# A change to a kernel

A Trainium2 kernel in Tile for eight cores. Each change is traced through the code before it is run; then its result is given, and at the end why.

## The inputs

From the reference program:

~~~python
D_MODEL = 1024
BATCH = 1
SEQ = 128
DEPTH = 2
DEC_BATCH = 1
DEC_SEQ = 128
PAST_LEN = 128
GRID_W = 64
N_MIXERS = 2
N_ATTN_LAYERS = (DEPTH + N_MIXERS - 1) // N_MIXERS
N_CONV_LAYERS = DEPTH // N_MIXERS
N_HEADS = 8
HEAD_DIM = 64
V_DIM = 2 * HEAD_DIM
ROPE_THETA = 10000.0
Q_BLOCK = 128
CONV_WIDTH = 31
N_EXPERTS = 16
N_GROUPS = 4
EXPERTS_PER_GROUP = N_EXPERTS // N_GROUPS
TOP_K = 2
D_EXPERT = 512
EPS = 1e-6
kernel_name = 'hybrid_diffattn_conformer_moe_prefix_dit_step'
~~~

The reference program's inputs, by name, type and shape, before any split over the cores:

~~~text
x_prompt: bfloat16 [1, 128, 1024]
x_sample: bfloat16 [1, 128, 1024]
cache_k: bfloat16 [1, 1, 128, 8, 128]
cache_v: bfloat16 [1, 1, 128, 8, 128]
c: bfloat16 [1, 1024]
c_ctx: bfloat16 [1024]
norm1_g: bfloat16 [2, 1024]
norm2_g: bfloat16 [2, 1024]
ada_w: bfloat16 [2, 1024, 6144]
ada_b: bfloat16 [2, 6144]
attn_w_qkv: bfloat16 [1, 1024, 3072]
attn_w_o: bfloat16 [1, 1024, 1024]
attn_lambda_q1: bfloat16 [1, 64]
attn_lambda_k1: bfloat16 [1, 64]
attn_lambda_q2: bfloat16 [1, 64]
attn_lambda_k2: bfloat16 [1, 64]
attn_subln_g: bfloat16 [1, 128]
conv_w_pw1: bfloat16 [1, 1024, 2048]
conv_b_pw1: bfloat16 [1, 2048]
conv_w_dw: bfloat16 [1, 31, 1024]
conv_b_dw: bfloat16 [1, 1024]
conv_ln_g: bfloat16 [1, 1024]
conv_ln_b: bfloat16 [1, 1024]
conv_w_pw2: bfloat16 [1, 1024, 1024]
conv_b_pw2: bfloat16 [1, 1024]
router_w: bfloat16 [1024, 16]
router_bias: bfloat16 [16]
moe_w_gate: bfloat16 [2, 16, 1024, 512]
moe_w_up: bfloat16 [2, 16, 1024, 512]
moe_w_down: bfloat16 [2, 16, 512, 1024]
final_norm_g: bfloat16 [1024]
~~~

## The kernel

This version passes the check below. Parts that the changes do not touch are left out, as marked.

~~~python
import math
import numpy as np
import concourse.bass as bass
import ml_dtypes
from concourse import mybir
ALL = ("core_a", "core_b", "hbm")
RG = [list(range(8))]
BF = mybir.dt.bfloat16
F32 = mybir.dt.float32
ACT = mybir.ActivationFunctionType
ALU = mybir.AluOpType
AX = mybir.AxisListType
EPS = 1e-6
def input_shard_spec():
    return {
        "x_prompt": (None, ALL, None),
        "x_sample": (None, ALL, None),
        "cache_k": (None, None, None, ALL, None),
        "cache_v": (None, None, None, ALL, None),
        "ada_w": (None, None, ALL),
        "ada_b": (None, ALL),
        "conv_w_dw": (None, None, ALL),
# ... lines 23 to 27 left out
def _rope_consts():
    t = np.arange(128)
    row, col = (t // 64).astype(np.float32), (t % 64).astype(np.float32)
# ... lines 31 to 33 left out
    C = np.zeros((128, 128), np.float32)
    S = np.zeros((128, 128), np.float32)
    R = np.zeros((128, 128), np.float32)
# ... lines 37 to 39 left out
        S[d] = sin[:, ax, f]
# ... lines 41 to 45 left out
def _bcast(ap, shape):
    return ap.broadcast_to(shape)
def kernel(tc, ins, outs):
# ... lines 49 to 56 left out
    thr_np = np.broadcast_to(np.tile(thr.reshape(1, 16), (1, 4)), (32, 64)).copy()
# ... lines 58 to 69 left out
    with es:
        W = es.enter_context(tc.sbuf_pool(name="W", bufs=1))
        P = es.enter_context(tc.sbuf_pool(name="P", bufs=1))
        PS = es.enter_context(tc.psum_pool(name="PS", bufs=2))
        def ps_misc(shape, dt, name):
            return PS.tile(shape, dt, name=name, tag="misc", bufs=2)
        def ps_gu(shape, dt, name):
            return PS.tile(shape, dt, name=name, tag="gu", bufs=3)
        def ps_y(shape, dt, name):
            return PS.tile(shape, dt, name=name, tag="y", bufs=2)
        SYNC = mybir.DependencyInfo(mybir.DependencyClass.Sync, mybir.DependencyReason.DATA)
        NOSYNC = mybir.DependencyInfo(mybir.DependencyClass.NoSync, mybir.DependencyReason.DATA)
        bulk_q = []
        gates = []
        def gate(inst):
            gates.append(inst)
        def bulk(dst, src, depth=3):
            d = nc.sync.dma_start(out=dst, in_=src)
            if not bulk_q:
                for f in (first[0], first[2], first[4]):
                    tc.add_manual_dep(d.ins, f.ins.name, NOSYNC, reason="order")
            if bulk_q:
                tc.add_manual_dep(d.ins, bulk_q[-1].ins.name, NOSYNC, reason="order")
            if len(bulk_q) >= depth:
                tc.add_manual_dep(d.ins, bulk_q[-depth].ins.name, SYNC, reason="depth")
            while gates:
                tc.add_manual_dep(d.ins, gates.pop().ins.name, SYNC, reason="gate")
            bulk_q.append(d)
        x_nat = P.tile([32, 1024], BF, name="x_nat", tag="nat")
        cond_r = P.tile([16, 128], BF, name="cond_r")
        cb = P.tile([128, 160], BF, name="cb")
        first = [
            nc.sync.dma_start(out=x_nat[0:16, :], in_=ins["x_prompt"][0]),
            nc.scalar.dma_start(out=x_nat[16:32, :], in_=ins["x_sample"][0]),
            nc.sync.dma_start(out=cb[:], in_=cb_d[:, :]),
            nc.scalar.dma_start(out=cond_r[0:8, :], in_=ins["c_ctx"][:].rearrange("(k p) -> k p", p=128)),
            nc.sync.dma_start(out=cond_r[8:16, :], in_=ins["c"][0].rearrange("(k p) -> k p", p=128)),
        ]
        ident = cb[:, 0:128]
        cf = P.tile([128, 512], F32, name="cf")
        Ct, St, rotT = cf[:, 0:128], cf[:, 128:256], cf[:, 256:384]
        thr_t, tmc = cf[0:32, 416:480], cf[0:32, 480:512]
        tri = cb[0:32, 128:160]
        VA = P.tile([45, 128], BF, name="VA")
        VB = P.tile([66, 128], BF, name="VB")
        vrow = {}
        off = [0, 45]
        def vload(t, name, src, n, eng=nc.sync):
            V = (VA, VB)[t]
            base = (0, 45)[t]
            eng.dma_start(out=V[off[t] - base : off[t] - base + n, :], in_=src)
            vrow[name] = off[t]
            off[t] += n
        vload(0, "ada_b", ins["ada_b"][:, :].rearrange("l (j p) -> (l j) p", p=128), 12, nc.scalar)
        vload(0, "n1g", ins["norm1_g"][:, :].rearrange("l (k p) -> (l k) p", p=128), 16, nc.scalar)
        vload(0, "n2g", ins["norm2_g"][:, :].rearrange("l (k p) -> (l k) p", p=128), 16, nc.scalar)
        vload(0, "subln", ins["attn_subln_g"][:, :], 1, nc.scalar)
        ada = [W.tile([128, 8, 768], BF, name=f"ada{l}", tag=f"ada{l}") for l in range(2)]
        adav = [ins["ada_w"][l].rearrange("(k p) n -> p k n", p=128) for l in range(2)]
        for k in range(0, 8, 2):
            bulk(ada[0][:, k : k + 2, :], adav[0][:, k : k + 2, :], depth=8)
        wqkv = W.tile([128, 8, 3, 128], BF, name="wqkv", tag="wqkv")
        qkvv = ins["attn_w_qkv"][0].rearrange("(k p) (c n) -> p k c n", p=128, c=3)
        def load_qkv(c):
            for h in range(2):
                bulk(wqkv[:, 4 * h : 4 * h + 4, c, :], qkvv[:, 4 * h : 4 * h + 4, c, bass.ds(pid * 128, 128)])
        load_qkv(0)
        load_qkv(1)
        ck = P.tile([128, 128], BF, name="ck")
        cv = P.tile([128, 128], BF, name="cv")
        lamr = P.tile([1, 256], BF, name="lamr")
        def load_sq(w, src, ks=range(8)):
            v = src.rearrange("(k p) n -> p k n", p=128)
            for k in ks:
                bulk(w[:, k, :], v[:, k, :])
        wg, wu, wd = {}, {}, {}
        def load_gu(l, e):
            tg = "A" if (l, e) in ((0, 0), (1, 1)) else f"{l}{e}"
            wg[l, e] = W.tile([128, 8, 512], BF, name=f"wg{l}{e}", tag="wg" + tg)
            wu[l, e] = W.tile([128, 8, 512], BF, name=f"wu{l}{e}", tag="wu" + tg)
            gv = ins["moe_w_gate"][l, e].rearrange("(k p) n -> p k n", p=128)
            uv = ins["moe_w_up"][l, e].rearrange("(k p) n -> p k n", p=128)
            for w, v in ((wg[l, e], gv), (wu[l, e], uv)):
                for k in range(0, 8, 2):
                    bulk(w[:, k : k + 2, :], v[:, k : k + 2, :])
        def load_d(l, e):
            tg = "A" if (l, e) in ((0, 0), (1, 1)) else f"{l}{e}"
            wd[l, e] = W.tile([128, 4, 1024], BF, name=f"wd{l}{e}", tag="wd" + tg)
            dv = ins["moe_w_down"][l, e].rearrange("(k p) n -> p k n", p=128)
            for k in range(4):
                bulk(wd[l, e][:, k, :], dv[:, k, :])
        ones_d = P.tile([128, 128], BF, name="ones_d")
        nc.vector.memset(ones_d[:], 1.0 / 1024.0)
        ones_f = P.tile([1, 128], F32, name="ones_f")
        nc.vector.memset(ones_f[:], 1.0)
        mhalf = P.tile([128, 2], F32, name="mhalf")
        nc.vector.memset(mhalf[:], -0.5)
        ones32 = P.tile([32, 128], BF, name="ones32")
        nc.vector.memset(ones32[:], 0.5)
        ysbB = [P.tile([128, 1024], BF, name=f"ysbB{l}") for l in range(2)]
        for l in range(2):
            nc.gpsimd.memset(ysbB[l][:], 0.0)
        upad = P.tile([128, 2, 158], BF, name="upad")
        nc.vector.memset(upad[:], 0.0)
        def allgather(dst, src, pattern, stream):
            with tc.collective(replica_groups=RG, shared_outs=[dst], sems=1, stream=stream) as cc:
                (recv,) = cc.sems
                inc = cc.remote_dma_broadcast_einops(dst, src, remote_sem=recv, repeat=pattern)
                cc.wait_inc(recv, inc, acquire=[dst])
        def alltoall(dst, src, pattern, stream):
            with tc.collective(replica_groups=RG, shared_outs=[dst], sems=1, stream=stream) as cc:
                (recv,) = cc.sems
                inc = cc.remote_dma_broadcast_einops(dst, src, remote_sem=recv, rearrange=pattern)
                cc.wait_inc(recv, inc, acquire=[dst])
        def load_small():
            nc.sync.dma_start(out=ck[:], in_=ins["cache_k"][0, 0, :, 0, :])
            nc.sync.dma_start(out=cv[:], in_=ins["cache_v"][0, 0, :, 0, :])
            for i, n in enumerate(["attn_lambda_q1", "attn_lambda_q2", "attn_lambda_k1", "attn_lambda_k2"]):
                nc.sync.dma_start(out=lamr[:, 64 * i : 64 * i + 64], in_=ins[n][:, :])
        ps_c = ps_misc([128, 16], BF, "ps_c")
        nc.tensor.transpose(ps_c[:], cond_r[:], ident[0:16, 0:16])
        condf = P.tile([128, 8, 2], F32, name="condf")
        cth = P.tile([128, 8, 2], F32, name="cth")
# ... lines 193 to 195 left out
        condT = P.tile([128, 8, 2, 2], BF, name="condT")
        nc.vector.tensor_copy(out=condT[:, :, 0, :], in_=condf[:])
        nc.vector.tensor_tensor(out=condT[:, :, 1, :], in0=condf[:], in1=condT[:, :, 0, :], op=ALU.subtract)
        mods = []
        def modulation(l):
            ps = ps_misc([128, 6, 2, 2], F32, f"ps_mod{l}")
            for k in range(8):
                for j in range(6):
                    nc.tensor.matmul(
                        ps[:, j].rearrange("p c s -> p (c s)"), lhsT=ada[l][:, k, 128 * j : 128 * j + 128],
                        rhs=condT[:, k].rearrange("p c s -> p (c s)"), start=(k == 0 and j == 0), stop=(k == 7 and j == 5),
                    )
            own = P.tile([128, 6, 2], F32, name=f"mod_own{l}")
# ... lines 209 to 216 left out
            if l == 0:
                gate(own_i)
                load_qkv(2)
                load_small()
            al = P.tile([128, 8, 6, 2], F32, name=f"mod_all{l}")
# ... lines 222 to 224 left out
            for n, (gname, c) in enumerate([("n1g", 1), ("n2g", 4)]):
                A = P.tile([128, 8, 2], F32, name=f"modA{l}_{n}")
# ... lines 227 to 239 left out
        xT = P.tile([128, 8, 32], F32, name="xT0", tag="x", bufs=2)
        nc.vector.tensor_copy(out=xT[:], in_=ps_x[:])
        eye128 = P.tile([128, 128], F32, name="eye128")
        nc.gpsimd.tensor_copy(out=eye128[:], in_=ident)
        VT = P.tile([128, 111], F32, name="VT")
        def transpose_V(t):
            V, lo, n = ((VA, 0, 45), (VB, 45, 66))[t]
            ps_v = ps_misc([128, n], BF, f"ps_v{t}")
            nc.tensor.transpose(ps_v[:], V[:], ident[0:n, 0:n])
            nc.vector.tensor_copy(out=VT[:, lo : lo + n], in_=ps_v[:])
        eye_ms = P.tile([32, 32], F32, name="eye_ms")
        nc.vector.tensor_scalar(out=eye_ms[:], in0=ident[0:32, 0:32], scalar1=1.0 / 1024, scalar2=None, op0=ALU.mult)
        eye_f = P.tile([32, 32], F32, name="eye_f")
        nc.vector.tensor_copy(out=eye_f[:], in_=ident[0:32, 0:32])
        def rstd_tok(xt, tag):
            ps = ps_misc([32, 32], F32, "ps_ss" + tag)
            for k in range(8):
                nc.tensor.matmul(ps[:], lhsT=xt[:, k, :], rhs=xt[:, k, :], start=(k == 0), stop=(k == 7))
            junk = P.tile([32, 32], F32, name="junk" + tag, tag="junk")
            ms = P.tile([32, 1], F32, name="ms" + tag, tag="ms")
            nc.vector.scalar_tensor_tensor(
                out=junk[:], in0=ps[:], scalar=1024.0 * EPS, in1=eye_ms[:], op0=ALU.add, op1=ALU.mult,
                accum_out=ms[:],
            )
            rs = P.tile([32, 1], F32, name="rs" + tag, tag="rs_tok")
            nc.gpsimd.tensor_tensor(out=rs[:], in0=ms[:], in1=mhalf[0:32, 0:1], op=ALU.pow)
            return rs
        def rstd_T(xt, tag, rs=None):
            rs = rstd_tok(xt, tag) if rs is None else rs
            ps = ps_misc([128, 32], F32, "ps_rb" + tag)
            nc.tensor.matmul(ps[:], lhsT=rs[:].broadcast_to([32, 128]), rhs=eye_f[:], start=True, stop=True)
            return ps
        def b4(ap):
            return ap.unsqueeze(3).broadcast_to([128, 8, 2, 16])
        def v4(t):
            return t[:].rearrange("p k (s i) -> p k s i", s=2)
        def modulate_T(xt, A, B, tag):
            ps = rstd_T(xt, tag)
            t = P.tile([128, 8, 32], F32, name="ht" + tag, tag="ht")
            nc.vector.tensor_tensor(out=v4(t), in0=v4(xt), in1=b4(A), op=ALU.mult)
            t2 = P.tile([128, 8, 32], F32, name="xn" + tag, tag="xn")
            nc.vector.tensor_tensor(
                out=t2[:], in0=t[:], in1=ps[:].unsqueeze(1).broadcast_to([128, 8, 32]), op=ALU.mult
            )
            hb = P.tile([128, 8, 32], BF, name="hb" + tag, tag="hb", bufs=2)
            hb_i = nc.vector.tensor_tensor(out=v4(hb), in0=v4(t2), in1=b4(B), op=ALU.add)
            return t2, hb, hb_i
        ps_r0 = rstd_T(xT, "l0a")
        xr = P.tile([128, 8, 32], F32, name="xr", tag="xn")
# ... lines 289 to 293 left out
        M = mods[0]
        h1f = P.tile([128, 8, 32], F32, name="h1f", tag="ht")
        h1a = P.tile([128, 8, 32], F32, name="h1a", tag="rt")
        h1o = [P.tile([128, 8, 32], BF, name=f"h1o{p}") for p in range(2)]
        h1r = W.tile([128, 2, 8, 8, 32], BF, name="h1r", tag="wd10")
# ... lines 299 to 309 left out
        wo = W.tile([128, 8, 1024], BF, name="wo", tag="wo")
        load_sq(wo, ins["attn_w_o"][0])
        rw_b = P.tile([128, 8, 16], BF, name="rw_b")
        nc.sync.dma_start(out=rw_b[:], in_=ins["router_w"][:, :].rearrange("(k p) e -> p k e", p=128))
        rbias_b = P.tile([32, 16], BF, name="rbias_b")
# ... lines 315 to 330 left out
        with tc.issue_after(lo_i.ins):
            lprod = P.tile([1, 2, 64], F32, name="lprod")
# ... lines 333 to 335 left out
            lsum = P.tile([1, 2], F32, name="lsum")
            nc.vector.tensor_reduce(out=lsum[:], in_=lprod[:], axis=AX.X, op=ALU.add)
            lexp = P.tile([1, 2], F32, name="lexp")
            nc.scalar.activation(out=lexp[:], in_=lsum[:], func=ACT.Exp)
            nlam1 = P.tile([1, 1], F32, name="nlam1")
# ... lines 341 to 346 left out
            nlam = P.tile([128, 1], F32, name="nlam")
# ... lines 348 to 350 left out
            ckT = P.tile([128, 128], F32, name="ckT")
# ... lines 352 to 366 left out
        qk = P.tile([128, 2, 2, 128], F32, name="qk")
# ... lines 368 to 376 left out
        kv_nat = P.tile([128, 2, 128], BF, name="kv_nat")
        v_lat = P.tile([128, 128], BF, name="v_lat")
        vt = P.tile([128, 2, 8, 16], BF, name="vt")
        nc.scalar.copy(out=vt[:], in_=ps_vt[:].rearrange("p r s i -> p s r i"))
# ... lines 381 to 383 left out
        nc.scalar.copy(out=kv_nat[:, 1, :], in_=ps_vn[:, 0, :])
        nc.scalar.copy(out=v_lat[:], in_=ps_vn[:, 1, :])
        rc = P.tile([128, 2, 128], F32, name="rc", tag="ht")
# ... lines 387 to 389 left out
        rs = P.tile([128, 2, 128], F32, name="rs", tag="rt")
# ... lines 391 to 393 left out
        qkr = P.tile([128, 2, 128], F32, name="qkr", tag="xn")
        nc.vector.tensor_tensor(out=qkr[:], in0=rc[:], in1=rs[:], op=ALU.add)
        ps_s = [ps_y([128, 3, 128], F32, f"ps_s{m}") for m in range(2)]
        for m in range(2):
            sl = slice(64 * m, 64 * m + 64)
            nc.tensor.matmul(ps_s[m][:, 0, :], lhsT=qk[sl, 0, 0, :], rhs=qk[sl, 1, 0, :], start=True, stop=True)
            nc.tensor.matmul(ps_s[m][:, 1, :], lhsT=qkr[sl, 0, :], rhs=ckT[sl, :], start=True, stop=True)
            nc.tensor.matmul(ps_s[m][:, 2, :], lhsT=qkr[sl, 0, :], rhs=qkr[sl, 1, :], start=True, stop=True)
        mx = P.tile([128, 2, 3], F32, name="mx")
        for m in range(2):
            nc.vector.tensor_reduce(out=mx[:, m, :], in_=ps_s[m][:], axis=AX.X, op=ALU.max)
        nc.vector.tensor_tensor(out=mx[:, :, 1], in0=mx[:, :, 1], in1=mx[:, :, 2], op=ALU.max)
        nmx = P.tile([128, 2, 2], F32, name="nmx")
        nc.vector.tensor_scalar(out=nmx[:], in0=mx[:, :, 0:2], scalar1=-0.125, scalar2=None, op0=ALU.mult)
        ee = P.tile([128, 2, 3, 128], BF, name="ee", tag="ee")
        sm = [P.tile([128, 2], F32, name=f"sm{s}") for s in range(2)]
        for s in range(2):
            for m in range(2):
                bl = slice(0, 1) if s == 0 else slice(1, 3)
                nc.scalar.activation(
                    out=ee[:, m, bl, :], in_=ps_s[m][:, bl, :], func=ACT.Exp, bias=nmx[:, m, s : s + 1], scale=0.125,
                    accum_out=sm[s][:, m : m + 1],
                )
        rr = [P.tile([128, 2], F32, name=f"rr{s}") for s in range(2)]
        aa = P.tile([128, 3, 128], BF, name="aa")
        a0 = P.tile([128, 3, 128], F32, name="a0")
        for s in range(2):
            bl = slice(0, 1) if s == 0 else slice(1, 3)
            nc.vector.reciprocal(out=rr[s][:], in_=sm[s][:])
            nc.vector.tensor_scalar(out=rr[s][:, 1:2], in0=rr[s][:, 1:2], scalar1=nlam[:], scalar2=None, op0=ALU.mult)
            nc.vector.tensor_scalar(
                out=a0[:, bl, :], in0=ee[:, 0, bl, :], scalar1=rr[s][:, 0:1], scalar2=None, op0=ALU.mult
            )
            nc.vector.scalar_tensor_tensor(
                out=aa[:, bl, :], in0=ee[:, 1, bl, :], scalar=rr[s][:, 1:2], in1=a0[:, bl, :],
                op0=ALU.mult, op1=ALU.add,
            )
        ps_a = ps_misc([128, 3, 128], BF, "ps_a")
        for b in range(3):
            nc.tensor.transpose(ps_a[:, b, :], aa[:, b, :], ident)
        aT = P.tile([128, 3, 128], BF, name="aT")
        nc.vector.tensor_copy(out=aT[:], in_=ps_a[:])
        ps_o = ps_misc([128, 2, 128], F32, "ps_o")
        nc.tensor.matmul(ps_o[:, 0, :], lhsT=aT[:, 0, :], rhs=kv_nat[:, 1, :], start=True, stop=True)
        nc.tensor.matmul(ps_o[:, 1, :], lhsT=aT[:, 1, :], rhs=cv[:], start=True, stop=False)
        nc.tensor.matmul(ps_o[:, 1, :], lhsT=aT[:, 2, :], rhs=v_lat[:], start=False, stop=True)
        osq = P.tile([128, 2, 128], F32, name="osq", tag="rt")
        oss = P.tile([128, 2], F32, name="oss")
        nc.scalar.activation(out=osq[:, 0, :], in_=ps_o[:, 0, :], func=ACT.Square, accum_out=oss[:, 0:1])
        osq_i = nc.scalar.activation(out=osq[:, 1, :], in_=ps_o[:, 1, :], func=ACT.Square, accum_out=oss[:, 1:2])
        with tc.issue_after(osq_i.ins):
            rw = P.tile([128, 8, 4, 2, 4], F32, name="rw")
            rbias = P.tile([32, 4, 2, 4], F32, name="rbias")
            for d in range(2):
                nc.scalar.copy(out=rw[:, :, :, d, :], in_=rw_b[:].rearrange("p k (g e) -> p k g e", g=4))
                nc.scalar.copy(out=rbias[:, :, d, :], in_=rbias_b[:].rearrange("p (g e) -> p g e", g=4))
        orr = P.tile([128, 2], F32, name="orr")
        nc.vector.tensor_scalar(out=orr[:], in0=oss[:], scalar1=1.0 / 128, scalar2=EPS, op0=ALU.mult, op1=ALU.add)
        nc.gpsimd.tensor_tensor(out=orr[:], in0=orr[:], in1=mhalf[:], op=ALU.pow)
        on = P.tile([128, 2, 128], BF, name="on")
        for s in range(2):
            nc.vector.tensor_scalar(
                out=on[:, s, :], in0=ps_o[:, s, :], scalar1=orr[:, s : s + 1], scalar2=None, op0=ALU.mult
            )
        ps_ot = ps_misc([128, 2, 128], BF, "ps_ot")
        for s in range(2):
            nc.tensor.transpose(ps_ot[:, s, :], on[:, s, :], ident)
        oT = P.tile([128, 8, 2, 16], BF, name="oT")
        oT_i = nc.vector.tensor_scalar(
            out=oT[:].rearrange("p r s i -> p s r i"), in0=ps_ot[:].rearrange("p s (r i) -> p s r i", r=8),
            scalar1=VT[:, vrow["subln"] : vrow["subln"] + 1], scalar2=1.0 - lam_init, op0=ALU.mult, op1=ALU.mult,
        )
        orec = P.tile([128, 8, 32], BF, name="orec")
# ... lines 467 to 469 left out
        load_d(0, 1)
        def proj_T(w, act, tag):
            ps = ps_misc([128, 8, 32], F32, "ps_pr" + tag)
            for dt in range(8):
                for k in range(8):
                    nc.tensor.matmul(
                        ps[:, dt, :], lhsT=w[:, k, 128 * dt : 128 * dt + 128], rhs=act[:, k, :],
                        start=(k == 0), stop=(k == 7),
                    )
            return ps
        def residual(xt, ps_mix, G, tag):
            t = P.tile([128, 8, 32], F32, name="rt" + tag, tag="rt")
            nc.vector.tensor_tensor(out=v4(t), in0=ps_mix, in1=b4(G), op=ALU.mult)
            x2 = P.tile([128, 8, 32], F32, name="x" + tag, tag="x", bufs=2)
            nc.vector.tensor_tensor(out=x2[:], in0=xt[:], in1=t[:], op=ALU.add)
            return x2
        ps_mix = proj_T(wo, orec, "wo")
        xT = residual(xT, ps_mix[:].rearrange("p k (s i) -> p k s i", s=2), M["G1"], "l0b")
        def send_kv():
            ps_kn = ps_misc([128, 128], F32, "ps_kn")
            nc.tensor.transpose(ps_kn[:], qk[:, 1, 0, :], eye128[:])
            nc.vector.tensor_copy(out=kv_nat[:, 0, :], in_=ps_kn[:])
            kvall = W.tile([128, 8, 256], BF, name="kvall", tag="wqkv")
            allgather(kvall[:], kv_nat[:].rearrange("p c n -> p (c n)"), "R p f -> S p R f", "kv")
            nc.sync.dma_start(out=outs[2][0, 0], in_=kvall[:, :, 0:128])
            nc.sync.dma_start(out=outs[3][0, 0], in_=kvall[:, :, 128:256])
        shift_r = {}
        def prep_router(l):
            bx = P.tile([128, 8, 32], F32, name=f"bx{l}", tag="rt")
            nc.vector.tensor_copy(out=v4(bx), in_=b4(mods[l]["B2"]))
            ps = ps_misc([32, 32], F32, f"ps_br{l}")
            for k in range(8):
                nc.tensor.matmul(
                    ps[:], lhsT=bx[:, k, :], rhs=rw[:, k].rearrange("p g d e -> p (g d e)"), start=(k == 0), stop=(k == 7)
                )
            shift_r[l] = P.tile([32, 32], F32, name=f"shift_r{l}")
            nc.vector.tensor_copy(out=shift_r[l][:], in_=ps[:])
        def moe(l, xT, M, during):
            T = f"m{l}"
            rs = rstd_tok(xT, T)
            t = P.tile([128, 8, 32], F32, name="ht" + T, tag="ht")
# ... lines 511 to 516 left out
            sc = P.tile([32, 4, 8], F32, name="sc" + T, tag="r_sc")
# ... lines 518 to 523 left out
            t2 = P.tile([128, 8, 32], F32, name="xn" + T, tag="xn")
# ... lines 525 to 527 left out
            hb = P.tile([128, 8, 32], BF, name="hb" + T, tag="hb", bufs=2)
            nc.vector.tensor_tensor(out=v4(hb), in0=v4(t2), in1=b4(M["B2"]), op=ALU.add)
            ps_n = ps_misc([32, 8, 128], BF, "ps_n" + T)
            hn = P.tile([32, 8, 128], BF, name="hn" + T, tag="nat")
# ... lines 532 to 537 left out
            sel = P.tile([32, 4, 8], F32, name="sel" + T, tag="r_sel")
# ... lines 539 to 542 left out
            pr = P.tile([32, 4, 2, 4], F32, name="pr" + T, tag="r_pr")
# ... lines 544 to 547 left out
            gsc = P.tile([32, 4], F32, name="gsc" + T, tag="r_gsc")
            nc.vector.tensor_reduce(out=gsc[:], in_=pr[:].rearrange("p g d e -> p g (d e)"), axis=AX.X, op=ALU.max)
            gd = P.tile([32, 4, 4], F32, name="gd" + T, tag="r_gd")
# ... lines 551 to 558 left out
            off_g = P.tile([32, 4], BF, name="offg" + T, tag="r_off")
# ... lines 560 to 562 left out
            pp = P.tile([32, 4, 32], BF, name="pp" + T, tag="r_pp")
# ... lines 564 to 567 left out
            hs = [P.tile([128, 8, 8, 16], BF, name=f"hs{p}{T}", tag=f"hs{p}") for p in range(2)]
# ... lines 569 to 577 left out
            def gather_out(p):
                for q in range(2):
                    src = ps_h[q][:, :, :, 16 * p : 16 * p + 16].rearrange("p k g c -> p g k c")
                    for d in range(2):
                        dst = hs[p][:].rearrange("p (g d) k c -> p d g k c", d=2)[:, d, :, 4 * q : 4 * q + 4, :]
                        if d == 0:
                            last = nc.vector.tensor_copy(out=dst, in_=src)
                        else:
                            nc.scalar.copy(out=dst, in_=src)
                return last
            hrec = [P.tile([128, 8, 8, 16], BF, name=f"hrec{p}{T}", tag=f"hrec{p}") for p in range(2)]
            def send_h(p):
                alltoall(
                    hrec[p][:].rearrange("p r k c -> p r (k c)"), hs[p][:].rearrange("p s k c -> p s (k c)"),
                    "R p S f -> S p R f", f"h{p}{T}",
                )
            hs_i = gather_out(0)
            send_h(0)
            during[0](hs_i)
            s4 = sel[:, :, 0:4]
            df = P.tile([32, 16, 4], F32, name="df" + T, tag="r_df")
# ... lines 599 to 604 left out
            rank = P.tile([32, 16], F32, name="rank" + T, tag="r_rank")
            nc.vector.tensor_reduce(out=rank[:], in_=df[:], axis=AX.X, op=ALU.add)
            gt = P.tile([32, 4, 4], F32, name="gt" + T, tag="r_gt")
# ... lines 608 to 611 left out
            den = P.tile([32, 4], F32, name="den" + T, tag="r_den")
            nc.vector.tensor_reduce(out=den[:], in_=gt[:], axis=AX.X, op=ALU.add)
            nc.vector.reciprocal(out=den[:], in_=den[:])
            gn = P.tile([32, 4, 4], F32, name="gn" + T, tag="r_gn")
# ... lines 616 to 618 left out
            dg = P.tile([32, 4, 4, 32], BF, name="dg" + T, tag="dg")
            nc.vector.tensor_tensor(
                out=dg[:], in0=gn[:].unsqueeze(3).broadcast_to([32, 4, 4, 32]),
                in1=pp[:].unsqueeze(2).broadcast_to([32, 4, 4, 32]), op=ALU.mult,
            )
            ps_g = ps_misc([128, 512], F32, "ps_g" + T)
            nc.tensor.matmul(
                ps_g[:], lhsT=ones32[:], rhs=dg[:].rearrange("p g e c -> p (g e c)"), start=True, stop=True
            )
            gsb = P.tile([128, 8, 64], BF, name="gsb", tag="gsb")
            nc.scalar.copy(out=gsb[:].rearrange("p r f -> p (r f)"), in_=ps_g[:])
            grec = P.tile([128, 8, 2, 32], BF, name=f"grec{l}", tag=f"grec{l}")
# ... lines 631 to 633 left out
            pd = P.tile([32, 2, 4, 2, 16], BF, name="pd" + T, tag="r_pd")
# ... lines 635 to 641 left out
            sct = P.tile([128, 2, 32], BF, name="sct" + T, tag="sct")
            nc.vector.tensor_copy(out=sct[:], in_=ps_s[:])
            fl = P.tile([1, 1], F32, name="fl" + T, tag="fl")
# ... lines 645 to 647 left out
            fli = P.tile([1, 1], mybir.dt.int32, name="fli" + T, tag=f"fli{l}")
            nc.vector.tensor_scalar(out=fli[:], in0=fl[:], scalar1=0.0, scalar2=None, op0=ALU.is_gt)
            firsts = {}
            def experts(p, ysb):
                act = P.tile([128, 2, 4, 128], BF, name=f"act{p}{T}", tag=f"act{p}")
                for e in range(2):
                    for fp in range(2):
# ... lines 655 to 664 left out
                        sg = P.tile([128, 2, 128], F32, name="sg", tag="sg", bufs=2)
                        ug = P.tile([128, 2, 128], F32, name="ug", tag="ug", bufs=2)
# ... lines 667 to 682 left out
                def down_mm(py, e, q):
                    for f in range(4):
                        nc.tensor.matmul(
                            py[:], lhsT=act[:, e, f, :], rhs=wd[l, e][:, f, 512 * q : 512 * q + 512],
                            start=(e == 0 and f == 0), stop=(e == 1 and f == 3),
                        )
                def down(after):
                    py = [ps_y([128, 512], F32, f"ps_y{p}{T}") for q in range(2)]
                    for q in range(2):
                        down_mm(py[q], 0, q)
                    for q in range(2):
                        down_mm(py[q], 1, q)
                        firsts["y", p] = nc.vector.tensor_copy(out=ysb[:, 512 * q : 512 * q + 256], in_=py[q][:, 0:256])
                        nc.scalar.copy(out=ysb[:, 512 * q + 256 : 512 * q + 512], in_=py[q][:, 256:512])
                        after(q)
                return down
            yrec = [P.tile([128, 1024], BF, name=f"yrec{p}{T}", tag=f"yrec{p}") for p in range(2)]
            ysbA = P.tile([128, 1024], BF, name=f"ysbA{T}", tag="ysbA")
# ... lines 701 to 719 left out
            for p in (0, 1):
                for dt in range(8):
# ... lines 722 to 724 left out
                    )
            return residual(xT, ps_sum[:].rearrange("p k (s i) -> p k s i", s=2), M["G2"], T)
        prep_router(0)
        transpose_V(1)
        diag = W.tile([128, 31, 128], BF, name="diag", tag="ada0")
        hbg = P.tile([128, 1], F32, name="hbg")
        bp = vrow["bpw1"]
        identh = P.tile([128, 128], BF, name="identh")
        nc.gpsimd.tensor_scalar(out=identh[:], in0=ident, scalar1=0.5, scalar2=None, op0=ALU.mult)
        def diag_pool():
            for w in range(1, 31, 2):
                nc.gpsimd.tensor_scalar(
                    out=diag[:, w, :], in0=ident, scalar1=VT[:, vrow["wdw"] + w : vrow["wdw"] + w + 1], scalar2=0.5,
                    op0=ALU.mult, op1=ALU.mult,
                )
            nc.gpsimd.tensor_scalar(out=hbg[:], in0=VT[:, bp + 1 : bp + 2], scalar1=0.5, scalar2=None, op0=ALU.mult)
        def diag_act():
            for w in range(0, 31, 2):
                nc.scalar.activation(
                    out=diag[:, w, :], in_=identh[:], func=ACT.Copy, scale=VT[:, vrow["wdw"] + w : vrow["wdw"] + w + 1]
                )
        wp1 = W.tile([128, 8, 2, 128], BF, name="wp1")
        wp2 = W.tile([128, 8, 1024], BF, name="wp2")
        def loads_mid(inst):
            gate(inst)
            for k in range(8):
                bulk(ada[1][:, k, :], adav[1][:, k, :])
            p1v = ins["conv_w_pw1"][0].rearrange("(k p) (c n) -> p k c n", p=128, c=2)
            for c in range(2):
                for h in range(2):
                    bulk(wp1[:, 4 * h : 4 * h + 4, c, :], p1v[:, 4 * h : 4 * h + 4, c, bass.ds(pid * 128, 128)])
        def loads_y(inst):
            gate(inst)
            load_sq(wp2, ins["conv_w_pw2"][0], range(4))
        def during0(pool_inst, act_inst, mm_inst):
            with tc.issue_after(pool_inst.ins):
                diag_pool()
            with tc.issue_after(act_inst.ins):
                diag_act()
            with tc.issue_after(mm_inst.ins):
                modulation(1)
                prep_router(1)
            send_kv()
        xT = moe(0, xT, M, (loads_mid, during0, loads_y))
        M = mods[1]
        _, hb, hb_i = modulate_T(xT, M["A1"], M["B1"], "l1a")
# ... lines 771 to 776 left out
        def bv(name):
            return VT[:, vrow[name] : vrow[name] + 8].unsqueeze(2).broadcast_to([128, 8, 32])
        def v4b(name):
            return (
                VT[:, vrow[name] : vrow[name] + 8].unsqueeze(2).unsqueeze(3).broadcast_to([128, 8, 2, 16])
            )
        hall = P.tile([128, 8, 8, 32], BF, name="hallc")
# ... lines 784 to 795 left out
        th = P.tile([128, 2, 128], F32, name="th", tag="rt")
# ... lines 797 to 806 left out
        csb = P.tile([128, 8, 2, 16], BF, name="csb")
# ... lines 808 to 811 left out
        crec = P.tile([128, 8, 32], BF, name="crec")
# ... lines 813 to 816 left out
        xc = P.tile([128, 8, 32], F32, name="xc", tag="h", bufs=2)
# ... lines 818 to 820 left out
        xbias = P.tile([128, 8, 32], F32, name="xbias", tag="h", bufs=2)
        nc.gpsimd.tensor_tensor(out=v4(xbias), in0=b4(M["G1"]), in1=v4b("bpw2"), op=ALU.mult)
        nc.gpsimd.tensor_tensor(out=xbias[:], in0=xbias[:], in1=xT[:], op=ALU.add)
        gh = P.tile([128, 8, 2], F32, name="gh")
        nc.gpsimd.tensor_scalar(out=gh[:], in0=M["G1"], scalar1=0.5, scalar2=None, op0=ALU.mult)
        ps_rl = rstd_T(xc, "ln")
        xcn = P.tile([128, 8, 32], F32, name="xcn", tag="xn")
        xcg = P.tile([128, 8, 32], F32, name="xcg", tag="ht")
# ... lines 829 to 833 left out
        us = P.tile([128, 8, 32], BF, name="us")
        uth = P.tile([128, 8, 32], F32, name="uth", tag="ht")
# ... lines 836 to 841 left out
        yb = P.tile([128, 8, 32], F32, name="yb", tag="ht")
        nc.vector.tensor_tensor(out=yb[:], in0=xT[:], in1=bv("fg"), op=ALU.mult)
        yn = P.tile([32, 1024], BF, name="yn", tag="nat")
# ... lines 845 to 852 left out
        yall = W.tile([32, 8, 1024], BF, name="yall", tag="wo")
# ... lines 854 to 860 left out
~~~

## The check

Each version is built for the chip and then run in the instruction-level simulator with its race detector on. The run must end, and the outputs must be finite and agree with the reference within bounds. A version can fail by a data race, a semaphore race, a deadlock, NaN or inf, wrong values, a read of memory that it has not written, or a refusal by the build. The simulator fills memory that was never written with NaN and refuses most reads of bytes that still belong to an earlier tile. Tile gives a tile its slot at its first write; tiles of one tag take their slots in the order in which the code first writes them, while other ready work may be reordered; a deadlock over slots is found when the kernel is built.

## Change 1, to the kernel above

~~~diff
--- before.py
+++ after.py
@@ -75,6 +75,11 @@
             return PS.tile(shape, dt, name=name, tag="misc", bufs=2)
         def ps_gu(shape, dt, name):
             return PS.tile(shape, dt, name=name, tag="gu", bufs=3)
+        ps_w = PS.tile([128, 512], F32, name="ps_w", tag="warm", bufs=1)
+        def warm(n, after, w, cols=512):
+            with tc.issue_after(after.ins):
+                for _ in range(n):
+                    nc.tensor.matmul(ps_w[:, 0:cols], lhsT=w[:, 0:128], rhs=w[:, 0:cols], start=True, stop=True)
         def ps_y(shape, dt, name):
             return PS.tile(shape, dt, name=name, tag="y", bufs=2)
         SYNC = mybir.DependencyInfo(mybir.DependencyClass.Sync, mybir.DependencyReason.DATA)
@@ -86,8 +91,7 @@
         def bulk(dst, src, depth=3):
             d = nc.sync.dma_start(out=dst, in_=src)
             if not bulk_q:
-                for f in (first[0], first[2], first[4]):
-                    tc.add_manual_dep(d.ins, f.ins.name, NOSYNC, reason="order")
+                tc.add_manual_dep(first[0].ins, d.ins.name, NOSYNC, reason="order")
             if bulk_q:
                 tc.add_manual_dep(d.ins, bulk_q[-1].ins.name, NOSYNC, reason="order")
             if len(bulk_q) >= depth:
@@ -106,6 +110,8 @@
             nc.sync.dma_start(out=cond_r[8:16, :], in_=ins["c"][0].rearrange("(k p) -> k p", p=128)),
         ]
         ident = cb[:, 0:128]
+        tabl = P.tile([1, 2], F32, name="tabl")
+        nc.vector.memset(tabl[:], 0.0)
         cf = P.tile([128, 512], F32, name="cf")
         Ct, St, rotT = cf[:, 0:128], cf[:, 128:256], cf[:, 256:384]
         thr_t, tmc = cf[0:32, 416:480], cf[0:32, 480:512]
@@ -124,6 +130,7 @@
         vload(0, "n1g", ins["norm1_g"][:, :].rearrange("l (k p) -> (l k) p", p=128), 16, nc.scalar)
         vload(0, "n2g", ins["norm2_g"][:, :].rearrange("l (k p) -> (l k) p", p=128), 16, nc.scalar)
         vload(0, "subln", ins["attn_subln_g"][:, :], 1, nc.scalar)
+        nc.scalar.activation(out=tabl[:], in_=tabl[:], func=ACT.Tanh)
         ada = [W.tile([128, 8, 768], BF, name=f"ada{l}", tag=f"ada{l}") for l in range(2)]
         adav = [ins["ada_w"][l].rearrange("(k p) n -> p k n", p=128) for l in range(2)]
         for k in range(0, 8, 2):
@@ -201,7 +208,7 @@
             ps = ps_misc([128, 6, 2, 2], F32, f"ps_mod{l}")
             for k in range(8):
                 for j in range(6):
-                    nc.tensor.matmul(
+                    mod_mm = nc.tensor.matmul(
                         ps[:, j].rearrange("p c s -> p (c s)"), lhsT=ada[l][:, k, 128 * j : 128 * j + 128],
                         rhs=condT[:, k].rearrange("p c s -> p (c s)"), start=(k == 0 and j == 0), stop=(k == 7 and j == 5),
                     )
@@ -215,6 +222,7 @@
                 out=own[:], in0=ps[:, :, 1, :], scalar=0.5, in1=own[:], op0=ALU.mult, op1=ALU.add
             )
             if l == 0:
+                warm(16, mod_mm, ada[0][:, 7, :])
                 gate(own_i)
                 load_qkv(2)
                 load_small()
@@ -393,76 +401,73 @@
         )
         qkr = P.tile([128, 2, 128], F32, name="qkr", tag="xn")
         nc.vector.tensor_tensor(out=qkr[:], in0=rc[:], in1=rs[:], op=ALU.add)
-        ps_s = [ps_y([128, 3, 128], F32, f"ps_s{m}") for m in range(2)]
-        for m in range(2):
-            sl = slice(64 * m, 64 * m + 64)
-            nc.tensor.matmul(ps_s[m][:, 0, :], lhsT=qk[sl, 0, 0, :], rhs=qk[sl, 1, 0, :], start=True, stop=True)
-            nc.tensor.matmul(ps_s[m][:, 1, :], lhsT=qkr[sl, 0, :], rhs=ckT[sl, :], start=True, stop=True)
-            nc.tensor.matmul(ps_s[m][:, 2, :], lhsT=qkr[sl, 0, :], rhs=qkr[sl, 1, :], start=True, stop=True)
-        mx = P.tile([128, 2, 3], F32, name="mx")
-        for m in range(2):
-            nc.vector.tensor_reduce(out=mx[:, m, :], in_=ps_s[m][:], axis=AX.X, op=ALU.max)
-        nc.vector.tensor_tensor(out=mx[:, :, 1], in0=mx[:, :, 1], in1=mx[:, :, 2], op=ALU.max)
-        nmx = P.tile([128, 2, 2], F32, name="nmx")
-        nc.vector.tensor_scalar(out=nmx[:], in0=mx[:, :, 0:2], scalar1=-0.125, scalar2=None, op0=ALU.mult)
-        ee = P.tile([128, 2, 3, 128], BF, name="ee", tag="ee")
-        sm = [P.tile([128, 2], F32, name=f"sm{s}") for s in range(2)]
-        for s in range(2):
+        def softmax(s, maps, n):
+            mx = P.tile([128, 2], F32, name=f"mx{s}")
+            nmx = P.tile([128, 2], F32, name=f"nmx{s}")
+            sm = P.tile([128, 2], F32, name=f"sm{s}")
+            rr = P.tile([128, 2], F32, name=f"rr{s}")
+            ee = P.tile([128, 2, n, 128], BF, name=f"ee{s}")
             for m in range(2):
-                bl = slice(0, 1) if s == 0 else slice(1, 3)
+                nc.vector.tensor_reduce(out=mx[:, m : m + 1], in_=maps[m], axis=AX.XY, op=ALU.max)
+                nc.vector.tensor_scalar(
+                    out=nmx[:, m : m + 1], in0=mx[:, m : m + 1], scalar1=-0.125, scalar2=None, op0=ALU.mult
+                )
                 nc.scalar.activation(
-                    out=ee[:, m, bl, :], in_=ps_s[m][:, bl, :], func=ACT.Exp, bias=nmx[:, m, s : s + 1], scale=0.125,
-                    accum_out=sm[s][:, m : m + 1],
-                )
-        rr = [P.tile([128, 2], F32, name=f"rr{s}") for s in range(2)]
-        aa = P.tile([128, 3, 128], BF, name="aa")
-        a0 = P.tile([128, 3, 128], F32, name="a0")
-        for s in range(2):
-            bl = slice(0, 1) if s == 0 else slice(1, 3)
-            nc.vector.reciprocal(out=rr[s][:], in_=sm[s][:])
-            nc.vector.tensor_scalar(out=rr[s][:, 1:2], in0=rr[s][:, 1:2], scalar1=nlam[:], scalar2=None, op0=ALU.mult)
-            nc.vector.tensor_scalar(
-                out=a0[:, bl, :], in0=ee[:, 0, bl, :], scalar1=rr[s][:, 0:1], scalar2=None, op0=ALU.mult
-            )
+                    out=ee[:, m], in_=maps[m], func=ACT.Exp, bias=nmx[:, m : m + 1], scale=0.125,
+                    accum_out=sm[:, m : m + 1],
+                )
+            aa = P.tile([128, n, 128], BF, name=f"aa{s}")
+            a0 = P.tile([128, n, 128], F32, name=f"a0{s}")
+            nc.vector.reciprocal(out=rr[:, 0:1], in_=sm[:, 0:1])
+            nc.vector.tensor_scalar(out=a0[:], in0=ee[:, 0], scalar1=rr[:, 0:1], scalar2=None, op0=ALU.mult)
+            nc.vector.reciprocal(out=rr[:, 1:2], in_=sm[:, 1:2])
+            nc.vector.tensor_scalar(out=rr[:, 1:2], in0=rr[:, 1:2], scalar1=nlam[:], scalar2=None, op0=ALU.mult)
             nc.vector.scalar_tensor_tensor(
-                out=aa[:, bl, :], in0=ee[:, 1, bl, :], scalar=rr[s][:, 1:2], in1=a0[:, bl, :],
-                op0=ALU.mult, op1=ALU.add,
-            )
-        ps_a = ps_misc([128, 3, 128], BF, "ps_a")
-        for b in range(3):
-            nc.tensor.transpose(ps_a[:, b, :], aa[:, b, :], ident)
-        aT = P.tile([128, 3, 128], BF, name="aT")
-        nc.vector.tensor_copy(out=aT[:], in_=ps_a[:])
-        ps_o = ps_misc([128, 2, 128], F32, "ps_o")
-        nc.tensor.matmul(ps_o[:, 0, :], lhsT=aT[:, 0, :], rhs=kv_nat[:, 1, :], start=True, stop=True)
-        nc.tensor.matmul(ps_o[:, 1, :], lhsT=aT[:, 1, :], rhs=cv[:], start=True, stop=False)
-        nc.tensor.matmul(ps_o[:, 1, :], lhsT=aT[:, 2, :], rhs=v_lat[:], start=False, stop=True)
-        osq = P.tile([128, 2, 128], F32, name="osq", tag="rt")
-        oss = P.tile([128, 2], F32, name="oss")
-        nc.scalar.activation(out=osq[:, 0, :], in_=ps_o[:, 0, :], func=ACT.Square, accum_out=oss[:, 0:1])
-        osq_i = nc.scalar.activation(out=osq[:, 1, :], in_=ps_o[:, 1, :], func=ACT.Square, accum_out=oss[:, 1:2])
-        with tc.issue_after(osq_i.ins):
+                out=aa[:], in0=ee[:, 1], scalar=rr[:, 1:2], in1=a0[:], op0=ALU.mult, op1=ALU.add
+            )
+            ps_a = (ps_gu if s else ps_misc)([128, n, 128], BF, f"ps_a{s}")
+            for b in range(n):
+                nc.tensor.transpose(ps_a[:, b, :], aa[:, b, :], ident)
+            aT = P.tile([128, n, 128], BF, name=f"aT{s}")
+            nc.vector.tensor_copy(out=aT[:], in_=ps_a[:])
+            return aT
+        oT = P.tile([128, 8, 2, 16], BF, name="oT")
+        def head_out(s, aT, vs):
+            ps_o = (ps_gu if s else ps_misc)([128, 128], F32, f"ps_o{s}")
+            for b, v in enumerate(vs):
+                nc.tensor.matmul(ps_o[:], lhsT=aT[:, b, :], rhs=v, start=(b == 0), stop=(b == len(vs) - 1))
+            osq = P.tile([128, 128], F32, name=f"osq{s}", tag="rt")
+            orr = P.tile([128, 1], F32, name=f"orr{s}")
+            sq = nc.scalar.activation(out=osq[:], in_=ps_o[:], func=ACT.Square, accum_out=orr[:])
+            nc.vector.tensor_scalar(out=orr[:], in0=orr[:], scalar1=1.0 / 128, scalar2=EPS, op0=ALU.mult, op1=ALU.add)
+            nc.gpsimd.tensor_tensor(out=orr[:], in0=orr[:], in1=mhalf[:, 0:1], op=ALU.pow)
+            on = P.tile([128, 128], BF, name=f"on{s}")
+            nc.vector.tensor_scalar(out=on[:], in0=ps_o[:], scalar1=orr[:], scalar2=None, op0=ALU.mult)
+            ps_ot = (ps_gu if s else ps_misc)([128, 128], BF, f"ps_ot{s}")
+            nc.tensor.transpose(ps_ot[:], on[:], ident)
+            i = nc.vector.tensor_scalar(
+                out=oT[:, :, s, :], in0=ps_ot[:].rearrange("p (r i) -> p r i", r=8),
+                scalar1=VT[:, vrow["subln"] : vrow["subln"] + 1], scalar2=1.0 - lam_init, op0=ALU.mult, op1=ALU.mult,
+            )
+            return sq, i
+        maps = [slice(64 * m, 64 * m + 64) for m in range(2)]
+        ps_sc = ps_misc([128, 2, 128], F32, "ps_sc")
+        for m, sl in enumerate(maps):
+            nc.tensor.matmul(ps_sc[:, m, :], lhsT=qk[sl, 0, 0, :], rhs=qk[sl, 1, 0, :], start=True, stop=True)
+        ps_sl = [ps_y([128, 2, 128], F32, f"ps_sl{m}") for m in range(2)]
+        for m, sl in enumerate(maps):
+            nc.tensor.matmul(ps_sl[m][:, 0, :], lhsT=qkr[sl, 0, :], rhs=ckT[sl, :], start=True, stop=True)
+            nc.tensor.matmul(ps_sl[m][:, 1, :], lhsT=qkr[sl, 0, :], rhs=qkr[sl, 1, :], start=True, stop=True)
+        aT1 = softmax(1, [ps_sl[m][:] for m in range(2)], 2)
+        aT0 = softmax(0, [ps_sc[:, m : m + 1, :] for m in range(2)], 1)
+        sq_i, oT_i = head_out(1, aT1, [cv[:], v_lat[:]])
+        head_out(0, aT0, [kv_nat[:, 1, :]])
+        with tc.issue_after(sq_i.ins):
             rw = P.tile([128, 8, 4, 2, 4], F32, name="rw")
             rbias = P.tile([32, 4, 2, 4], F32, name="rbias")
             for d in range(2):
                 nc.scalar.copy(out=rw[:, :, :, d, :], in_=rw_b[:].rearrange("p k (g e) -> p k g e", g=4))
                 nc.scalar.copy(out=rbias[:, :, d, :], in_=rbias_b[:].rearrange("p (g e) -> p g e", g=4))
-        orr = P.tile([128, 2], F32, name="orr")
-        nc.vector.tensor_scalar(out=orr[:], in0=oss[:], scalar1=1.0 / 128, scalar2=EPS, op0=ALU.mult, op1=ALU.add)
-        nc.gpsimd.tensor_tensor(out=orr[:], in0=orr[:], in1=mhalf[:], op=ALU.pow)
-        on = P.tile([128, 2, 128], BF, name="on")
-        for s in range(2):
-            nc.vector.tensor_scalar(
-                out=on[:, s, :], in0=ps_o[:, s, :], scalar1=orr[:, s : s + 1], scalar2=None, op0=ALU.mult
-            )
-        ps_ot = ps_misc([128, 2, 128], BF, "ps_ot")
-        for s in range(2):
-            nc.tensor.transpose(ps_ot[:, s, :], on[:, s, :], ident)
-        oT = P.tile([128, 8, 2, 16], BF, name="oT")
-        oT_i = nc.vector.tensor_scalar(
-            out=oT[:].rearrange("p r s i -> p s r i"), in0=ps_ot[:].rearrange("p s (r i) -> p s r i", r=8),
-            scalar1=VT[:, vrow["subln"] : vrow["subln"] + 1], scalar2=1.0 - lam_init, op0=ALU.mult, op1=ALU.mult,
-        )
         orec = P.tile([128, 8, 32], BF, name="orec")
         alltoall(orec[:], oT[:].rearrange("p r s i -> p r (s i)"), "R p S f -> S p R f", "o")
         gate(oT_i)
@@ -483,6 +488,20 @@
             x2 = P.tile([128, 8, 32], F32, name="x" + tag, tag="x", bufs=2)
             nc.vector.tensor_tensor(out=x2[:], in0=xt[:], in1=t[:], op=ALU.add)
             return x2
+        shift_r = {}
+        def prep_router(l):
+            bx = P.tile([128, 8, 32], F32, name=f"bx{l}", tag="rt")
+            nc.vector.tensor_copy(out=v4(bx), in_=b4(mods[l]["B2"]))
+            ps = ps_misc([32, 32], F32, f"ps_br{l}")
+            for k in range(8):
+                nc.tensor.matmul(
+                    ps[:], lhsT=bx[:, k, :], rhs=rw[:, k].rearrange("p g d e -> p (g d e)"), start=(k == 0), stop=(k == 7)
+                )
+            shift_r[l] = P.tile([32, 32], F32, name=f"shift_r{l}")
+            nc.vector.tensor_copy(out=shift_r[l][:], in_=ps[:])
+        with tc.issue_after(oT_i.ins):
+            prep_router(0)
+            transpose_V(1)
         ps_mix = proj_T(wo, orec, "wo")
         xT = residual(xT, ps_mix[:].rearrange("p k (s i) -> p k s i", s=2), M["G1"], "l0b")
         def send_kv():
@@ -493,17 +512,6 @@
             allgather(kvall[:], kv_nat[:].rearrange("p c n -> p (c n)"), "R p f -> S p R f", "kv")
             nc.sync.dma_start(out=outs[2][0, 0], in_=kvall[:, :, 0:128])
             nc.sync.dma_start(out=outs[3][0, 0], in_=kvall[:, :, 128:256])
-        shift_r = {}
-        def prep_router(l):
-            bx = P.tile([128, 8, 32], F32, name=f"bx{l}", tag="rt")
-            nc.vector.tensor_copy(out=v4(bx), in_=b4(mods[l]["B2"]))
-            ps = ps_misc([32, 32], F32, f"ps_br{l}")
-            for k in range(8):
-                nc.tensor.matmul(
-                    ps[:], lhsT=bx[:, k, :], rhs=rw[:, k].rearrange("p g d e -> p (g d e)"), start=(k == 0), stop=(k == 7)
-                )
-            shift_r[l] = P.tile([32, 32], F32, name=f"shift_r{l}")
-            nc.vector.tensor_copy(out=shift_r[l][:], in_=ps[:])
         def moe(l, xT, M, during):
             T = f"m{l}"
             rs = rstd_tok(xT, T)
@@ -576,14 +584,15 @@
                         rhs=pp[:].rearrange("p g c -> p (g c)"), start=True, stop=True,
                     )
             def gather_out(p):
+                last = []
                 for q in range(2):
                     src = ps_h[q][:, :, :, 16 * p : 16 * p + 16].rearrange("p k g c -> p g k c")
                     for d in range(2):
                         dst = hs[p][:].rearrange("p (g d) k c -> p d g k c", d=2)[:, d, :, 4 * q : 4 * q + 4, :]
                         if d == 0:
-                            last = nc.vector.tensor_copy(out=dst, in_=src)
+                            last.append(nc.vector.tensor_copy(out=dst, in_=src))
                         else:
-                            nc.scalar.copy(out=dst, in_=src)
+                            last.append(nc.scalar.copy(out=dst, in_=src))
                 return last
             hrec = [P.tile([128, 8, 8, 16], BF, name=f"hrec{p}{T}", tag=f"hrec{p}") for p in range(2)]
             def send_h(p):
@@ -593,7 +602,7 @@
                 )
             hs_i = gather_out(0)
             send_h(0)
-            during[0](hs_i)
+            during[0](hs_i[2])
             s4 = sel[:, :, 0:4]
             df = P.tile([32, 16, 4], F32, name="df" + T, tag="r_df")
             nc.vector.tensor_tensor(
@@ -617,16 +626,18 @@
                 out=gn[:], in0=gt[:], in1=den[:].unsqueeze(2).broadcast_to([32, 4, 4]), op=ALU.mult
             )
             dg = P.tile([32, 4, 4, 32], BF, name="dg" + T, tag="dg")
-            nc.vector.tensor_tensor(
-                out=dg[:], in0=gn[:].unsqueeze(3).broadcast_to([32, 4, 4, 32]),
-                in1=pp[:].unsqueeze(2).broadcast_to([32, 4, 4, 32]), op=ALU.mult,
-            )
+            with tc.issue_after(hs_i[2].ins):
+                nc.vector.tensor_tensor(
+                    out=dg[:], in0=gn[:].unsqueeze(3).broadcast_to([32, 4, 4, 32]),
+                    in1=pp[:].unsqueeze(2).broadcast_to([32, 4, 4, 32]), op=ALU.mult,
+                )
             ps_g = ps_misc([128, 512], F32, "ps_g" + T)
             nc.tensor.matmul(
                 ps_g[:], lhsT=ones32[:], rhs=dg[:].rearrange("p g e c -> p (g e c)"), start=True, stop=True
             )
             gsb = P.tile([128, 8, 64], BF, name="gsb", tag="gsb")
-            nc.scalar.copy(out=gsb[:].rearrange("p r f -> p (r f)"), in_=ps_g[:])
+            with tc.issue_after(hs_i[3].ins):
+                nc.scalar.copy(out=gsb[:].rearrange("p r f -> p (r f)"), in_=ps_g[:])
             grec = P.tile([128, 8, 2, 32], BF, name=f"grec{l}", tag=f"grec{l}")
             alltoall(grec[:].rearrange("p r e t -> p r (e t)"), gsb[:], "R p S f -> S p R f", "g" + T)
             gather_out(1)
@@ -724,8 +735,6 @@
                         start=(p == 0 and dt == 0), stop=(p == 1 and dt == 7),
                     )
             return residual(xT, ps_sum[:].rearrange("p k (s i) -> p k s i", s=2), M["G2"], T)
-        prep_router(0)
-        transpose_V(1)
         diag = W.tile([128, 31, 128], BF, name="diag", tag="ada0")
         hbg = P.tile([128, 1], F32, name="hbg")
         bp = vrow["bpw1"]
~~~

### Trace

1. Hunks in order.
 - `ps_w`: a PSUM tile, tag "warm", bufs=1, plus the helper `warm`.
 - `bulk`: the first bulk load's three order edges are replaced by one edge whose first argument is `first[0].ins`.
 - `tabl` [1,2] F32: a vector memset, later a scalar `Tanh` in place.
 - `modulation`: the matmul is bound to `mod_mm`, and `warm(16, mod_mm, ada[0][:, 7, :])` runs for l == 0.
 - Attention: rewritten as `softmax` and `head_out`. PSUM tiles are `ps_sc` (misc), `ps_sl0/1` (y), `ps_a1, ps_o1, ps_ot1` (gu) and `ps_a0, ps_o0, ps_ot0` (misc). `osq` uses tag "rt".
 - `prep_router(0)` and `transpose_V(1)` move ahead of `proj_T(wo, ...)`.
 - `gather_out` returns a list. The `dg` write and the `gsb` copy get `issue_after` edges.

2. Does PSUM still fit? Printed tags: misc 2, gu 3, y 2, which is 7 banks. `ps_w` is 512 × 4 = 2048 bytes, one bank. The total is 8 of 8.

3. Are the warm matmuls legal? `ada[0][:, 7, :]` is [128, 768], so `w[:, 0:128]` and `w[:, 0:512]` lie inside it, and both are bf16. Each matmul has start and stop set and K=128. Sixteen writes on one engine from one full-height row tile land in issue order, as the Trainium skill's TensorE page states. Nobody reads `ps_w`. The bytes of `ada[0][:, 7]` come from the fourth bulk load (k=6,7), which the modulation matmuls already read. `diag` (tag "ada0") takes that slot only after these readers, which are traced earlier. The `issue_after` edge points to an earlier TensorE matmul, so it forms no cycle.

4. Could the reversed edge make a cycle? In `tc.add_manual_dep(d.ins, bulk_q[-1].ins.name, ...)` the first argument is the later instruction, so `first[0]` now follows the first bulk load d. d writes `ada[0][:, 0:2, :]`, the first tile of tag "ada0". At that call `bulk_q` and `gates` are both empty, so d waits on nothing. `first[0]` writes `x_nat`, which d does not touch. The edge runs from d to `first[0]` and nothing leads back. Readers of `x_nat` keep their data dependencies.

5. `tabl`: the memset writes both elements before the activation reads them, and Tile sees the overlap. tanh(0) = 0 is finite, and nobody reads it later.

6. Context scores. The new lines are:
 `ps_sc = ps_misc([128, 2, 128], F32, "ps_sc")`
 `nc.tensor.matmul(ps_sc[:, m, :], lhsT=qk[sl, 0, 0, :], rhs=qk[sl, 1, 0, :], start=True, stop=True)`
 For m=0, `sl` is partitions 0..63, output bytes 0..511. For m=1, `sl` is 64..127, output bytes 512..1023 of the same tile. The tile is 1024 bytes, so both land in one 2 KiB bank, on all 128 output partitions and so all four quadrants.

7. Is the pair ordered? The row position of a matmul follows the start partition of its SBUF operands. m=0 sits on the array's rows 0..63 and m=1 on rows 64..127: two different row tiles. The Trainium skill's TensorE page says that matmuls in distinct row groups run at the same time, starting about 4 ns apart, and that they complete in program order. Program order of completion does not keep the 128 columns of one stream from reaching the bank while the other's do. The skill's PSUM page says that different row tiles may not access one bank at the same time, that software must synchronise them, and that such writes raise a collision from 4 fp32 columns upward. Here there are 128.

8. Could something close it? Tile orders two TensorE instructions by queue only, which does not cover different row tiles. No semaphore or other engine's access stands between the trips m=0 and m=1: the first reader of `ps_sc` is in `softmax(0, ...)`, after both. Both trips have the same inputs, `qk`, so they become ready together. Scheduling `ps_sl` work between them is not required by any line.

9. Did the removed code have this? It used `ps_s[m]`, one y tile per m, hence one bank per row tile. The new `ps_sl[m]` keeps that: `ps_sl[0]` receives only rows 0..63, `ps_sl[1]` only 64..127. Only `ps_sc` merges them. The finding stands: an unsynchronised write pair in one bank.

10. Would the values suffer apart from that? Start on m=1 clears the bank's written bits but not its data, and m=0 is already a closed single-matmul group. So accumulation is not at fault.

11. Slots. misc order: `ps_sc`, `ps_a0`, `ps_o0`, `ps_ot0`, `ps_br0`, `ps_v1`, `ps_prwo`. `ps_o0` takes the slot of `ps_sc` after the Exp of s=0; `ps_ot0` takes that of `ps_a0` after the `aT0` copy. gu has three slots for `ps_a1, ps_o1, ps_ot1`. Each release hangs only on earlier work, so no deadlock appears.

12. Tag "rt": `rs`, `osq1`, `osq0`, `bx0`, then the residual's `t`. Each one's readers come before the next first write. Explicit names such as `aT0/aT1` give separate slots, as the passing `sm0/sm1` pair needs.

13. Shapes: `ee[:, m]` is [128, n, 128], matching `maps[m]`. `oT[:, :, s, :]` is [128, 8, 16], matching the rearranged `ps_ot`. The exchange reads all of `oT`, so it depends on both halves even though `gate(oT_i)` names only s=1. `orr` is filled by `accum_out` before its in-place scaling.

14. Moved block: `rw` is written just above, `mods[0]` exists, and `VT` column 44 (subln: 12+16+16) does not overlap columns 45..110. The VB loads are left out; `bp = vrow["bpw1"]` at top level, before `moe` is called, places their tracing earlier. Their exact line is not guessed.

15. `gather_out` appends vector, scalar, vector, scalar. So `hs_i[2]` is the vector copy used for `dg` and the gate, and `hs_i[3]` the scalar copy used for `gsb`. Both edges point backwards on the same engine, and the list is used consistently.

16. Weighing: the only fault found is the write pair of m=0 and m=1 into `ps_sc`, two row tiles in one bank with queue order alone. It is met early, in the attention block, and nothing printed separates the pair. The remaining doubt is whether the check flags this pair. The forecast is a PSUM bank conflict reported as a race.

Verdict before the run: it fails with a data race (chance of passing: 27 in 100).

### Result

The version failed with a data race.

~~~text
concourse.bass_interp.WorkerRaceCondition: Worker process crashed during simulation: 1 (exit code 1), 3 (exit code 1), 4 (exit code 1), 6 (exit code 1), 7 (exit code 1)
Worker 1 raised bass_rust.PsumBankConflict: PSUM bank conflict (core 0): PE WRITE(ps_sc_429) and the earlier PE WRITE(ps_sc_429) both use PSUM bank 1, partitions 0-31, and nothing orders them: the earlier instruction is PE instruction #247 and engine PE is only synchronized with PE instructions through #242. PSUM collision: two Tensor Engine matmuls from different row tiles (stationary operands at SBUF partitions 0 and 64, tiling mode 64x128) write the same PSUM bank quadrant (partitions 0-127 and 0-127) without ordering. The PE array runs different row tiles of one tiling mode concurrently; o [cut]
Prior Instruction I-430 :  PE Matmult wait:S[DVE_88]>=32 out=[dt.float32@ps_sc_429_set:[[256, 128], [1, 128]]] in=[dt.float32@qk_405_set+256:[[512, 64], [1, 128]], dt.float32@qk_405_set:[[512, 64], [1, 128]]] start_tensor_calc=True stop_tensor_calc=True tile_size=(64, 128) tile_position=(0, 0)  layer=timed_kernel
Current Instruction I-431 :  PE Matmult out=[dt.float32@ps_sc_429_set+128:[[256, 128], [1, 128]]] in=[dt.float32@qk_405_set+33024:[[512, 64], [1, 128]], dt.float32@qk_405_set+32768:[[512, 64], [1, 128]]] start_tensor_calc=True stop_tensor_calc=True tile_size=(64, 128) tile_position=(64, 0)  update:S[PE_88]+=2 layer=timed_kernel
Prior Instruction Traceback:
File "kernel.py", line 456, in kernel
nc.tensor.matmul(ps_sc[:, m, :], lhsT=qk[sl, 0, 0, :], rhs=qk[sl, 1, 0, :], start=True, stop=True)
Current Instruction Traceback:
File "kernel.py", line 456, in tile_ow
~~~

## Trying a fix

Step 7 found this fault. The two `ps_sc_429` writes (I-430, I-431; `tile_position` (0, 0) and (64, 0)) share bank 1; PE is synchronized only through #242, not #247. The message is cut. Each row tile needs its own bank, as `ps_sl[m]` already has.

~~~diff
--- before.py
+++ after.py
@@ -452,7 +452,7 @@
             return sq, i
         maps = [slice(64 * m, 64 * m + 64) for m in range(2)]
-        ps_sc = ps_misc([128, 2, 128], F32, "ps_sc")
+        ps_sc = [ps_misc([128, 1, 128], F32, f"ps_sc{m}") for m in range(2)]
         for m, sl in enumerate(maps):
-            nc.tensor.matmul(ps_sc[:, m, :], lhsT=qk[sl, 0, 0, :], rhs=qk[sl, 1, 0, :], start=True, stop=True)
+            nc.tensor.matmul(ps_sc[m][:, 0, :], lhsT=qk[sl, 0, 0, :], rhs=qk[sl, 1, 0, :], start=True, stop=True)
         ps_sl = [ps_y([128, 2, 128], F32, f"ps_sl{m}") for m in range(2)]
         for m, sl in enumerate(maps):
@@ -460,5 +460,5 @@
             nc.tensor.matmul(ps_sl[m][:, 1, :], lhsT=qkr[sl, 0, :], rhs=qkr[sl, 1, :], start=True, stop=True)
         aT1 = softmax(1, [ps_sl[m][:] for m in range(2)], 2)
-        aT0 = softmax(0, [ps_sc[:, m : m + 1, :] for m in range(2)], 1)
+        aT0 = softmax(0, [ps_sc[m][:] for m in range(2)], 1)
         sq_i, oT_i = head_out(1, aT1, [cv[:], v_lat[:]])
         head_out(0, aT0, [kv_nat[:, 1, :]])
~~~

Two live tiles never share a bank, so the row tiles part. PSUM stays at 8 banks. Both misc slots are now held until the context Exp reads end; the next misc tile, `ps_a0`, is first written after those reads, and `ps_a1` uses gu, so no slot cycle appears. The left-out misc users before this point are likely released already. The main risk is a second fault in the unsimulated later part, such as the moved router block. Chance of passing: 80 in 100.

The patched version passed the check.

The patched version passed, so the two banks remove the reported conflict and the later part holds in the simulator; it was not run on a chip. The patch cures the fault. It takes one more misc slot during the context scores and gives up no part of the change. That the left-out misc users are released by then was a guess.

## Why change 1 failed

The deciding rule is on the Trainium skill's PSUM page: different row tiles may not access one bank at the same time, and software must synchronise them. Before the change `ps_s[m]` gave each row tile a bank of its own.

On a chip the pair would do harm: the same page reports error 1004 measured for such writes at 4 or more fp32 columns, and here there are 128.

The trace in hindsight. The forecast was right. Steps 6 to 9 decided it.

Step 11 holds for the failing version: its misc list follows the order of the calls as far as `proj_T`. In the patched version the list begins with `ps_sc0` and `ps_sc1`, and `ps_a0` is first written after both Exp reads of the context scores, which it needs anyway.

Step 14 did not see the VB loads, which are left out, and inferred their place from `bp`. That line stands after the moved `transpose_V(1)`, so it does not show that the loads come before it. The patched version keeps the moved call and passed, which settles the doubt.

The failing run settles step 16's doubt whether the check flags this pair. Steps 4 and 11 found no deadlock, and the simulation did start.

To carry over. When a rewrite merges per-half score tiles into one PSUM tile, check the start partitions of the matmul operands: writes from different row tiles of one tiling mode into one bank and quadrant need separate banks or quadrants, or a synchronisation, since TensorE queue order does not separate them.
